# A change to a kernel

A Trainium2 kernel in raw Bass. Each change is traced through the code before it is run; then its result is given, and at the end why.

## The inputs

From the reference program:

~~~python
D_MODEL = 1024
BATCH = 1
SEQ = 512
DEPTH = 1
MIX_WIDTH = D_MODEL
CONV_WIDTH = MIX_WIDTH // 2
CONV_GROUPS = 8
CONV_K = 3
MLSTM_HEADS = 4
MLSTM_V_DIM = (MIX_WIDTH - CONV_WIDTH) // MLSTM_HEADS
MLSTM_QK_DIM = MLSTM_V_DIM // 2
CHUNK = 128
D_FF = 2816
FFN_RESIDUAL_SCALE = 0.5
EPS = 1e-6
NEG_INF = -1e30
IN_SIZES = (CONV_WIDTH, CONV_WIDTH, CONV_WIDTH,
            MLSTM_HEADS * MLSTM_QK_DIM, MLSTM_HEADS * MLSTM_QK_DIM,
            MLSTM_HEADS * MLSTM_V_DIM, MLSTM_HEADS * MLSTM_V_DIM,
            2 * MLSTM_HEADS, 2 * MLSTM_HEADS)
W_IN_COLS = sum(IN_SIZES)
N_HEADS = 16
HEAD_DIM = D_MODEL // N_HEADS
D_ATTN = N_HEADS * HEAD_DIM
BLOCK_Q = 128
SB_SCALE = HEAD_DIM ** -0.5
POOL_WINDOWS = (2, 4, 8, 16)
N_POOL_GROUPS = len(POOL_WINDOWS)
D_POOL = D_MODEL
POOL_GROUP_DIM = D_POOL // N_POOL_GROUPS
SPLITS = (D_ATTN, D_ATTN, D_ATTN, D_ATTN, D_POOL, D_POOL, D_MODEL, D_MODEL)
IN_COLS = sum(SPLITS)
_drawn_inputs = setup_inputs
def setup_inputs(seed=0):
    out = dict(first_inputs(seed))
    for name, value in second_inputs(seed + 1).items():
        if name != "x":
            out[name + "_2"] = value
    return out
def setup_inputs(seed=0):
    import zlib
    import numpy as np
    out = dict(_drawn_inputs(seed))
    spreads = {}
    factors = {'conv_b': 4.475,
     'gate_i_bias': 8.0,
     'mlstm_norm': 3.189,
     'norm_ffn2_post': 3.614,
     'norm_gain_2': 8.0,
     'b_ada_2': 8.0,
     'pool_scale_2': 8.0}
    for name, (base, spread) in spreads.items():
        noise = np.random.default_rng([zlib.crc32(name.encode()), seed]).standard_normal(out[name].shape)
        drawn = base * np.exp(spread * noise) if base else spread * noise
        out[name] = __import__('jax').numpy.asarray(drawn.astype(out[name].dtype))
    for name, factor in factors.items():
        out[name] = (out[name] * factor).astype(out[name].dtype)
    return out
~~~

## The kernel

This version passes the check below. Parts that the changes do not touch are left out, as marked.

~~~python
import concourse.bass as bass
from concourse import mybir
from contextlib import ExitStack
fp32 = mybir.dt.float32
f32r = mybir.dt.float32r
bf16 = mybir.dt.bfloat16
ALU = mybir.AluOpType
ACT = mybir.ActivationFunctionType
AX = mybir.AxisListType
P = 128
T = 512
TB = T // P
D = 1024
KD = D // P
FF = 2816
KF = FF // P
SLOT = 2048
CB = SLOT // KD
# ... lines 19 to 22 left out
DK = 64
DV = 128
CONV = 512
QO, KO, VO, OO, GO = 3 * CONV, 3 * CONV + 256, 3 * CONV + 512, 3 * CONV + 1024, 3 * CONV + 1536
PAIRS = 8
WINDOWS = (2, 4, 8, 16)
ZSCALE = 0.125
NFI = 2 * FF // CB
NFO = KF // 2
# ... lines 32 to 37 left out
S_ATT = S_F2O + NFO
S_POOL = S_ATT + 2 * PAIRS
S_FIN = S_POOL + 9
S_OUT = S_FIN + 16
# ... lines 42 to 62 left out
for _, _, during in MIXER:
    for k in sorted(during):
        for step in during[k]:
            if step[0] in ("S", "cols", "bc", "vt", "hy"):
# ... lines 67 to 84 stand in the diff
        if self.i is not None:
            at = self.i * self.per + at
        instruction.then_inc(self.sem, 1)
        self.engine.wait_ge(self.sem, at)
def program(nc, a, out):
    with ExitStack() as ctx:
        keep = ctx
        def sb(name, shape, dt=fp32, where=None):
            return (where or keep).enter_context(nc.sbuf_tensor(name, shape, dt))
# ... lines 94 to 96 left out
        ah = sb("ah", [P, KD, T], f32r)
        al = sb("al", [P, KD, T], f32r)
# ... lines 99 to 107 left out
        ident = sb("ident", [P, P])
# ... lines 109 to 162 left out
        frow, brow, crow = E[0:64, 0, 2, :], E[0:64, 0, 3, :], E[0:64, 1, 0, :]
        with ExitStack() as phase:
            gah = sb("gah", [P, KD, T], f32r, where=phase)
            gal = sb("gal", [P, KD, T], f32r, where=phase)
# ... lines 167 to 182 stand in the diff
            with ExitStack() as inner:
                zb = sb("zb", [P, KD, T], where=inner)
                uS = sb("uS", [P, 2, T], where=inner)
                p1 = sb("p1", [P, 2, T], where=inner)
            mg = sb("mg", [P, KD, T], where=phase)
            sm = sb("sm", [P, 2, T], where=phase)
            sn = sb("sn", [P, 2, T], where=phase)
        sb2, m1, p2, m2, sz = tt, tt, sq, sq, h7
        ps = ctx.enter_context(nc.psum_tensor("ps", [P, 8, T], fp32))
        raw_full = [sem(f"raw_full{i}") for i in range(2)]
        hi_done, lo_done = sem("hi_done"), sem("lo_done")
        slot_used = sem("slot_used")
# ... lines 195 to 204 left out
        rhi_done, rlo_done = sem("rhi_done"), sem("rlo_done")
# ... lines 206 to 216 left out
        q_mm, sig_done, w_done, t_mm, thi_done, tlo_done = sem("q_mm"), sem("sig_done"), sem("w_done"), sem("t_mm"), sem("thi_done"), sem("tlo_done")
        v_mm, vhi_done, vlo_done, pv_mm, ga_done, gah_done, gal_done = sem("v_mm"), sem("vhi_done"), sem("vlo_done"), sem("pv_mm"), sem("ga_done"), sem("gah_done"), sem("gal_done")
        qe_done, ke_done, ve_done, sz_done, zs_done = sem("qe_done"), sem("ke_done"), sem("ve_done"), sem("sz_done"), sem("zs_done")
        u_in, zsig, zb_done, d_done, dhi_done, dlo_done = sem("u_in"), sem("zsig"), sem("zb_done"), sem("d_done"), sem("dhi_done"), sem("dlo_done")
        pw_mm, yb_t, ybh_done, ybl_done = sem("pw_mm"), sem("yb_t"), sem("ybh_done"), sem("ybl_done")
        sm_done, m_done, mg_done = sem("sm_done"), sem("m_done"), sem("mg_done")
# ... lines 223 to 240 left out
        W1I, W1O = wview("w_ffn1_in"), wview("w_ffn1_out")
        W2I, W2O = wview("w_ffn2_in"), wview("w_ffn2_out")
        WMI, WMO = wview("w_mix_in"), wview("w_mix_out")
        WHI, WHO = wview("w_in_2"), wview("w_out_2")
# ... lines 245 to 250 stand in the diff
            for b in range(TB):
                sp.dma_start(xtok[:, b, :], a["x"][0, b * P:(b + 1) * P, :]).then_inc(x_in, 16)
            def load(n, source):
                w = raw[n % 2][:, :].rearrange("p (k c) -> p k c", k=source.shape[1])
                sp.dma_start(w, source).then_inc(raw_full[n % 2], 16)
            def load_two(n, left, right):
                w = raw[n % 2][:, :].rearrange("p (k c) -> p k c", k=KD)
# ... lines 258 to 266 stand in the diff
                with sp.Fori(0, NFO // 2) as i:
                    chunk = [sp.snap(i * 4), sp.snap(i * 4 + 2)]
                    for j in range(2):
                        sp.wait_ge(lo_done, i * 2 + (base_out + j - 1))
                        load(base_out + j, w_out[:, bass.ds(chunk[j], 2), :])
                sp.wait_ge(lo_done, base_out + NFO - 2)
                load(base_out + NFO - 1, w_out[:, 2 * (NFO - 1):2 * NFO, :])
            ffn(S_F1I, W1I, S_F1O, W1O)
            for j, (p, kind, _) in enumerate(MIXER):
                n = S_MIX + j
                sp.wait_ge(lo_done, n - 1)
# ... lines 278 to 282 left out
            for j in range(4):
                sp.wait_ge(lo_done, S_MO + j - 1)
                load(S_MO + j, WMO[:, 2 * MIX_OUT[j]:2 * MIX_OUT[j] + 2, :])
            ffn(S_F2I, W2I, S_F2O, W2O)
            with sp.Fori(0, PAIRS) as p:
                at = [sp.snap(p * P + m * D) for m in range(4)]
                for j in range(2):
                    sp.wait_ge(lo_done, p * 2 + (S_ATT + j - 1))
                    load_two(S_ATT + j, WHI[:, :, bass.ds(at[2 * j], P)], WHI[:, :, bass.ds(at[2 * j + 1], P)])
            for j, (kind, g) in enumerate(POOL_ORDER):
                sp.wait_ge(lo_done, S_POOL + j - 1)
# ... lines 294 to 298 left out
            sp.wait_ge(lo_done, S_POOL + 7)
            load(S_POOL + 8, PWV)
            with sp.Fori(1, 5) as c:
                at = [sp.snap(c * CB + (c0 - CB)) for c0 in (6 * D, 0, 7 * D, 0)]
                for j, w in enumerate((WHI, WBA, WHI, WBB)):
                    sp.wait_ge(lo_done, c * 4 + (S_FIN + j - 5))
                    load(S_FIN + j, w[:, :, bass.ds(at[j], CB)])
            for j in range(4):
                sp.wait_ge(lo_done, S_OUT + j - 1)
# ... lines 308 to 310 left out
            sp.wait_ge(ota_done, 3)
            sp.wait_ge(otv_done, 5)
            for c in half:
                sp.dma_start(view[:, :, c], outS[:, :, c]).then_inc(out_done, 16)
            sp.wait_ge(out_done, 16 * 2)
# ... lines 316 to 320 left out
        def _(pool):
            chain = Chain(pool, pool_self)
# ... lines 323 to 342 left out
            with pool.Fori(0, 3 * KD) as j:
# ... lines 344 to 348 left out
                chain.link(nc.gpsimd.tensor_tensor(ada_raw[:, 0:4, :], ada_raw[:, 0:4, :], ada_raw[:, 4:8, :], ALU.add))
                chain.link(nc.gpsimd.tensor_tensor(ada_raw[:, 0:2, :], ada_raw[:, 0:2, :], ada_raw[:, 2:4, :], ALU.add))
# ... lines 351 to 353 left out
            chain.leave(3 * KD)
            pool.wait_ge(slot_used, S_MIX)
            nc.gpsimd.memset(gh[:].bitcast(fp32), 0.0)
            nc.gpsimd.memset(ux[:, :, 0:1], 0.0)
            nc.gpsimd.memset(ux[:, :, T + 1:T + 2], 0.0)
            nc.gpsimd.memset(gl[:].bitcast(fp32), 0.0).then_inc(gpad, 1)
# ... lines 360 to 366 stand in the diff
            reader = pf_dve if what in DVE_EVAC else pf_act
            evacuated[p, what] = reader, 1 + sum(r is reader for r, _ in evacuated.values())
        R_F1, R_MO, R_F2, R_OUT = 0, NFO, NFO + 4, 2 * NFO + 4
        def whole(o, last, j):
            return (bank_done, 7 * o + j + 1) if j < 7 else (slot_used, last + 1)
# ... lines 372 to 377 left out
        def _(act):
            chain = Chain(act, act_self)
            at = 0
            for name, rows in vectors:
                act.dma_start(par_rows[at:at + rows, :], flat(a[name]).rearrange("(r p) -> r p", p=P)).then_inc(par_in, 16)
# ... lines 383 to 390 left out
            def hi(n, i=0):
                step = landed[n] - landed[n - 2] if n >= 2 else 16
                act.wait_ge(raw_full[n % 2], i * step + landed[n])
                if n >= 2:
                    act.wait_ge(slot_used, i * 2 + (n - 1))
                nc.scalar.activation(wh[n % 2][:], raw[n % 2][:], ACT.Copy).then_inc(hi_done, 1)
# ... lines 397 to 430 left out
            def ffn(f, stage, base_in, base_out):
                def unit(j, i=0):
# ... lines 433 to 476 left out
            def mixer_step(kind, *step):
# ... lines 478 to 515 left out
                elif kind == "split":
                    unit = MIX_OUT[step[0]]
# ... lines 518 to 520 left out
            for n, (p, what, during) in enumerate(MIXER):
# ... lines 522 to 533 left out
                elif what == "o":
                    nc.scalar.activation(sgo[:, 2 * p:2 * p + 2, :], ps[:, b:b + 2, :], ACT.Sigmoid).then_inc(pf_act, 1)
                elif what == "cg":
                    if p:
                        act.wait_ge(*evacuated[0, "hc"])
                    nc.scalar.activation(cgS[:], ps[:, b:b + 2, :], ACT.Copy).then_inc(pf_act, 1)
            act.wait_ge(y_done, 4)
            nc.scalar.activation(ah[:, 0:2, :], yT[:, 6:8, :], ACT.Copy).then_inc(rhi_done, 1)
            hi(S_MO + 1)
            act.wait_ge(*evacuated[1, "bg"])
            nc.scalar.activation(ah[:, 2:4, :], yT[:, 2:4, :], ACT.Copy).then_inc(rhi_done, 1)
# ... lines 545 to 556 left out
            def att_step(step, r):
                kind, h = step[0], step[1] if len(step) > 1 else 0
                if kind == "Q":
                    i = step[2]
                    idx, n = 4 * h + i, (i + 1) * P
                    act.wait_ge(q_mm, r * 8 + (idx + 1))
                    act.wait_ge(w_done, r * 8 + max(idx - 1, 0))
                    nc.scalar.activation(g1[:, idx % 2, 0:n], ps[:, 4 + idx % 2, 0:n], ACT.Sigmoid, scale=-1.0)
                    nc.scalar.activation(be[:, idx % 2, 0:n], ps[:, 4 + idx % 2, 0:n], ACT.Sigmoid).then_inc(sig_done, 1)
                elif kind == "V":
                    act.wait_ge(v_mm, r + 1)
                    act.wait_ge(pv_mm, r * 2)
                    bank = ps[:, 6, :].rearrange("p (b d) -> p b d", d=P)
                    for e in range(2):
                        last = nc.scalar.activation(vph[:, e, :, DK * e:DK * e + DK], bank[:, :, DK * e:DK * e + DK], ACT.Copy)
                    last.then_inc(vhi_done, 1)
                elif kind == "T":
                    i = step[2]
                    idx = 4 * h + i
                    act.wait_ge(t_mm, r * 8 + (idx + 1))
                    act.wait_ge(pv_mm, r * 2 + h)
                    nc.scalar.activation(wTh[:, 0:i + 1, i * P:(i + 1) * P],
                                         ps[:, 6, 0:(i + 1) * P].rearrange("p (b t) -> p b t", t=P), ACT.Copy).then_inc(thi_done, 1)
            def att_out(r):
# ... lines 581 to 609 stand in the diff
                        act.wait_ge(w_done, 8 * PAIRS)
                    else:
                        act.wait_ge(d_done, g)
                    nc.scalar.activation(uS[:], ps[:, b:b + 2, :], ACT.Copy).then_inc(u_in, 1)
                else:
                    act.wait_ge(zb_done, g)
                    nc.scalar.activation(sb2[:], ps[:, b:b + 2, :], ACT.Sigmoid).then_inc(zsig, 1)
            def pool_hi(g):
                act.wait_ge(d_done, g + 1)
                source = p1 if g in (1, 3) else p2
# ... lines 620 to 625 stand in the diff
                    att_out(PAIRS - 1)
# ... lines 627 to 641 stand in the diff
                    act.wait_ge(slot_used, c * 4 + (n + 1))
# ... lines 643 to 656 stand in the diff
            squares(7, lambda j, k: act.wait_ge(x_ready, 8 * 4 + j + 1))
            root(7)
            act.wait_ge(rstd_done, 8)
            for n in OUT_ACT:
                act.wait_ge(ot_mm, n + 1)
                k = OUT_ORDER[n]
                for b in range(TB):
                    last = nc.scalar.activation(outS[:, b, k * P:(k + 1) * P], ps[:, k, b * P:(b + 1) * P], ACT.Copy, scale=r4[:, b:b + 1])
                last.then_inc(ota_done, 1)
        @block.vector
        def _(dve):
            chain = Chain(dve, dve_self)
            def lo(n, i=0):
                dve.wait_ge(hi_done, i * 2 + (n + 1))
                nc.vector.tensor_tensor(wl[n % 2][:], raw[n % 2][:], wh[n % 2][:].bitcast(fp32), ALU.subtract).then_inc(lo_done, 1)
            def variance(stage, bank, spread=True):
# ... lines 673 to 676 left out
                if spread:
                    nc.vector.tensor_tensor(diag[:], ident[:].unsqueeze(1).to_broadcast([P, TB, P]),
                                            r4[:].unsqueeze(2).to_broadcast([P, TB, P]), ALU.mult).then_inc(diag_done, 1)
                    dve.wait_ge(rb_done, stage + 1)
            def pre_norm(stage, pre, gain, shift=False):
                variance(stage, 4)
                def scaled(j):
# ... lines 684 to 686 left out
                    nc.vector.scalar_tensor_tensor(tt[:, j % 2, :], xT[:, k, :], gain(k), ps[:, 4, :], ALU.mult, ALU.mult).then_inc(t_done, 1)
                scaled(0)
                for j, k in enumerate(ORDER):
# ... lines 690 to 692 left out
                    if shift:
                        nc.vector.scalar_tensor_tensor(al[:, k, :], tt[:, j % 2, :], mod[:, k:k + 1], ah[:, k, :].bitcast(fp32),
                                                       ALU.add, ALU.subtract).then_inc(a_ready, 1)
                    else:
                        nc.vector.tensor_tensor(al[:, k, :], tt[:, j % 2, :], ah[:, k, :].bitcast(fp32), ALU.subtract).then_inc(a_ready, 1)
            def scaled_lo(j, pre, gain):
                k = ORDER[j]
                dve.wait_ge(ah_done, 8 * pre + j + 1)
                nc.vector.scalar_tensor_tensor(al[:, k, :], xT[:, k, :], pcol(gain, k), ah[:, k, :].bitcast(fp32),
                                               ALU.mult, ALU.subtract).then_inc(a_ready, 1)
# ... lines 703 to 724 left out
            def ffn(f, stage, base_in, base_out):
                r2 = rstd[:].unsqueeze(1).to_broadcast([P, 2, T])
                def unit(j, i=0):
# ... lines 728 to 730 left out
                def pair(i, units=()):
# ... lines 732 to 738 left out
                    gate = ps[:, 6:8, :] if isinstance(i, int) and i == 0 else ps[:, 0:2, :]
# ... lines 740 to 780 left out
            def mixer_step(kind, *step):
# ... lines 782 to 815 left out
                elif kind == "mm":
# ... lines 817 to 820 left out
                    each = d4[:].unsqueeze(2).to_broadcast([P, TB, DV])
# ... lines 822 to 851 left out
                elif kind == "split":
                    unit = MIX_OUT[step[0]]
                    dve.wait_ge(rhi_done, R_MO + step[0] + 1)
                    nc.vector.tensor_tensor(yl[:, step[0], :, :], yT[:, 2 * unit:2 * unit + 2, :], yh[:, step[0], :, :].bitcast(fp32),
                                            ALU.subtract).then_inc(rlo_done, 1)
            for n, (p, what, during) in enumerate(MIXER):
# ... lines 858 to 863 left out
                if what == "hc":
                    dve.wait_ge(slot_used, S_MIX + n + 1)
                    dve.wait_ge(*evacuated[p, "cg"])
                    nc.vector.tensor_tensor(ux[:, :, 1:T + 1], cgS[:], ps[:, b:b + 2, :], ALU.mult).then_inc(pf_dve, 1)
# ... lines 868 to 876 left out
                elif what == "bg":
                    dve.wait_ge(slot_used, S_MIX + n + 1)
                    nc.vector.tensor_tensor(yT[:, 2 * p:2 * p + 2, :], ct[:], ps[:, b:b + 2, :], ALU.mult).then_inc(pf_dve, 1)
            for j in range(2):
                unit = MIX_OUT[2 + j]
                dve.wait_ge(rhi_done, R_MO + j + 3)
                nc.vector.tensor_tensor(al[:, 2 * j:2 * j + 2, :], yT[:, 2 * unit:2 * unit + 2, :], ah[:, 2 * j:2 * j + 2, :].bitcast(fp32),
                                        ALU.subtract).then_inc(rlo_done, 1)
# ... lines 885 to 888 left out
            lo(S_F2I + 1)
            ffn(1, 4, S_F2I, S_F2O)
            post_norm(5, 2, S_ATT - 1, "norm_ffn2_post", 0.5, 3)
            pre_norm(6, 3, lambda k: gmod[:, k:k + 1], shift=True)
            lo(S_ATT + 1)
            dve.wait_ge(att_init, 1)
            def att_step(step, r):
                kind, h = step[0], step[1] if len(step) > 1 else 0
                if kind == "Q":
# ... lines 898 to 907 stand in the diff
                    for e in range(2):
                        cols = slice(DK * e, DK * e + DK)
                        last = nc.vector.tensor_tensor(vpl[:, e, :, cols], bank[:, :, cols], vph[:, e, :, cols].bitcast(fp32), ALU.subtract)
                    last.then_inc(vlo_done, 1)
                elif kind == "T":
                    i = step[2]
                    idx = 4 * h + i
                    dve.wait_ge(thi_done, r * 8 + (idx + 1))
                    place = (slice(None), slice(0, i + 1), slice(i * P, (i + 1) * P))
                    nc.vector.tensor_tensor(wTl[place], ps[:, 6, 0:(i + 1) * P].rearrange("p (b t) -> p b t", t=P),
                                            wTh[place].bitcast(fp32), ALU.subtract).then_inc(tlo_done, 1)
            def att_out(r):
                one = slice(r, r + 1) if isinstance(r, int) else bass.ds(r, 1)
                dve.wait_ge(pv_mm, r * 2 + 2)
                dve.wait_ge(gah_done, r)
# ... lines 923 to 947 stand in the diff
                if g:
                    dve.wait_ge(dlo_done, g)
                w = WINDOWS[g]
                source, target, reach = uS, p1, 1
                while reach < w:
                    nc.vector.tensor_copy(target[:, :, 0:reach], source[:, :, 0:reach])
                    chain.link(nc.vector.tensor_tensor(target[:, :, reach:T], source[:, :, reach:T], source[:, :, 0:T - reach], ALU.add))
                    source, target, reach = target, (p2 if target is p1 else p1), 2 * reach
                chain.link(nc.vector.tensor_tensor(target[:, :, 0:w], source[:, :, 0:w],
                                                   invc[:, g, 0:w].unsqueeze(1).to_broadcast([P, 2, w]), ALU.mult))
                nc.vector.tensor_tensor(target[:, :, 0:w], target[:, :, 0:w], uS[:, :, 0:w], ALU.subtract)
                nc.vector.scalar_tensor_tensor(target[:, :, w:T], source[:, :, w:T], 1.0 / w, uS[:, :, w:T],
                                               ALU.mult, ALU.subtract).then_inc(d_done, 1)
                dve.wait_ge(dhi_done, g + 1)
                nc.vector.tensor_tensor(dl[:, 2 * g:2 * g + 2, :], target[:], dh[:, 2 * g:2 * g + 2, :].bitcast(fp32),
# ... lines 963 to 974 stand in the diff
                    att_out(PAIRS - 1)
# ... lines 976 to 985 stand in the diff
                else:
                    dve.wait_ge(slot_used, S_FIN)
                part = p1 if g % 2 == 0 else p2
# ... lines 989 to 991 left out
                for c in range(2):
                    last = nc.vector.scalar_tensor_tensor(part[:, c, :], ps[:, 2 * (g % 2) + c, :], pcol("pool_scale_2", 2 * g + c),
                                                          zb[:, 2 * g + c, :], ALU.mult, ALU.mult)
                last.then_inc(yb_t, 1)
                dve.wait_ge(ybh_done, g + 1)
# ... lines 997 to 1003 stand in the diff
                    nc.vector.tensor_tensor(wl[n % 2][:], raw[n % 2][:], wh[n % 2][:].bitcast(fp32), ALU.subtract).then_inc(lo_done, 1)
                    if j == 1:
                        dve.wait_ge(sm_done, c * 2 + 1)
# ... lines 1007 to 1022 stand in the diff
                k = ORDER[j]
                dve.wait_ge(x_ready, 8 * 4 + j + 1)
                if j >= 3:
                    dve.wait_ge(ot_mm, j - 2)
                target = h7[:] if k == 7 else tt[:, j % 2, :]
                nc.vector.tensor_scalar(target, xT[:, k, :], pcol("final_gain_2", k), None, ALU.mult).then_inc(t_done, 1)
            for j, k in enumerate(ORDER):
                dve.wait_ge(*whole(3, S_END - 1, j))
                nc.vector.scalar_tensor_tensor(xT[:, k, :], ps[:, k, :], mod[:, 16 + k:17 + k], xT[:, k, :], ALU.mult, ALU.add).then_inc(x_ready, 1)
# ... lines 1032 to 1035 left out
            for n in OUT_DVE:
                dve.wait_ge(ot_mm, n + 1)
                k = OUT_ORDER[n]
                nc.vector.tensor_tensor(outS[:, :, k * P:(k + 1) * P], ps[:, k, :].rearrange("p (b d) -> p b d", d=P),
                                        r4[:].unsqueeze(2).to_broadcast([P, TB, P]), ALU.mult).then_inc(otv_done, 1)
        @block.tensor
        def _(pe):
# ... lines 1043 to 1046 left out
            def in_slot(n, i, banks, moving, steps=None, ready=None, each=2):
                pe.wait_ge(lo_done, i * each + (n + 1))
                for j, k in enumerate(ORDER):
                    if steps:
                        steps(j)
                    if ready is not None:
                        pe.wait_ge(a_ready, 8 * ready + j + 1)
                    for c in range(2):
                        at = slice(k * CB + c * P, k * CB + (c + 1) * P)
                        last = three(ps[:, banks + c, :], (wh[n % 2][:, at], wl[n % 2][:, at]),
                                     (moving[0][:, k, :], moving[1][:, k, :]), j == 0, j == KD - 1)
                last.then_inc(slot_used, 1)
            def out_slot(n, i, moving, ready, first=False, blocks=range(KD), before=None):
                pe.wait_ge(lo_done, i * 2 + (n + 1))
                pe.wait_ge(rlo_done, ready)
                for kk in range(2):
                    for c in blocks:
                        if kk == 0 and before:
                            before(c)
                        at = slice(kk * D + c * P, kk * D + (c + 1) * P)
                        end = three(ps[:, c, :], (wh[n % 2][:, at], wl[n % 2][:, at]), (moving[0][:, kk, :], moving[1][:, kk, :]),
                                    first and kk == 0, False)
                end.then_inc(slot_used, 1)
            def last_slot(n, moving, ready, o, stage, before=None, whole_bank=None):
                pe.wait_ge(lo_done, n + 1)
                pe.wait_ge(rlo_done, ready)
                for j, c in enumerate(ORDER):
                    for kk in range(2):
                        at = slice(kk * D + c * P, kk * D + (c + 1) * P)
                        end = three(ps[:, c, :], (wh[n % 2][:, at], wl[n % 2][:, at]), (moving[0][:, kk, :], moving[1][:, kk, :]),
# ... lines 1077 to 1100 left out
            def ffn(f, pre, stage, base_in, base_out, o):
                def pair(i):
                    first = isinstance(i, int) and i == 0
# ... lines 1104 to 1117 left out
                def unit(j, i=0, **more):
                    out_slot(base_out + j, i, (rh[:, j % 2, :, :], rl[:, j % 2, :, :]), i * 2 + ((R_F1, R_F2)[f] + j + 1), **more)
                def free(c):
                    if c == 0:
                        pe.wait_ge(gt_done, (f + 1) * NFO)
                    if c == 2:
                        pe.wait_ge(ut_done, (f + 1) * NFO)
# ... lines 1125 to 1150 left out
            def mixer_step(kind, *step):
# ... lines 1152 to 1161 left out
                elif kind == "cols":
                    pe.wait_ge(erow_done, 1)
                    bank = use_work(kind)
                    for w, source in enumerate((crow, erow)):
                        for b in range(TB):
                            at = (w * TB + b) * 64
# ... lines 1168 to 1179 left out
                elif kind == "vt":
                    p, h = step
                    pe.wait_ge(*evacuated[p, "v"])
                    bank = use_work(kind, *step)
# ... lines 1184 to 1186 left out
                elif kind == "mm":
# ... lines 1188 to 1194 left out
                    for sums_of in ("numerator", "denominator"):
                        for j, (t, b) in enumerate(seen):
                            if sums_of == "numerator":
                                target, moving = ps[:, 6, t * P:(t + 1) * P], vS[:, h, b, :]
                            else:
                                target, moving = ps[:, 7, t:t + 1], ones[:, 0:1]
                            last = nc.tensor.matmul(target, E[:, u % 2, b, t * P:(t + 1) * P], moving, start=j == 0, stop=j == len(seen) - 1)
                    last.then_inc(u_mm, 1)
                elif kind == "hy":
                    p, h = step
                    pe.wait_ge(hn_done, 2 * p + h + 1)
                    bank = use_work(kind, *step)
# ... lines 1207 to 1216 left out
            def free(c):
                if c == 4:
                    pe.wait_ge(wk_free, len(WORK))
                    pe.wait_ge(h_done, 8)
                if c == 0:
                    pe.wait_ge(*evacuated[1, "hc"])
                if c == 2:
                    pe.wait_ge(*evacuated[1, "bg"])
            for j in range(3):
                moving = (yh[:, j, :, :], yl[:, j, :, :]) if j < 2 else (ah[:, 0:2, :], al[:, 0:2, :])
                out_slot(S_MO + j, 0, moving, R_MO + j + 1, first=j == 0, blocks=[4, 5, 6, 7, 0, 1, 2, 3], before=free if j == 0 else None)
            last_slot(S_F2I - 1, (ah[:, 2:4, :], al[:, 2:4, :]), R_MO + 4, 1, 3, lambda: pe.wait_ge(h7_done, 2))
# ... lines 1229 to 1232 left out
            spread(6, 4)
            def att_step(step, r):
                kind, h = step[0], step[1] if len(step) > 1 else 0
                if kind == "Q":
# ... lines 1237 to 1247 stand in the diff
                    pe.wait_ge(tlo_done, r * 8)
                    for b in range(TB):
                        last = nc.tensor.transpose(ps[:, 6, b * P:(b + 1) * P], v2[:, b * P:(b + 1) * P], ident[:])
                    last.then_inc(v_mm, 1)
                elif kind == "T":
                    i = step[2]
                    idx = 4 * h + i
                    pe.wait_ge(w_done, r * 8 + (idx + 1))
                    if idx == 0:
                        pe.wait_ge(vlo_done, r + 1)
# ... lines 1258 to 1264 stand in the diff
                    if h == 0:
                        pe.wait_ge(ga_done, r)
                    for b in range(TB):
                        last = three(ps[:, 7, b * P:T], (vph[:, h, b, :], vpl[:, h, b, :]), (wTh[:, b, b * P:T], wTl[:, b, b * P:T]),
                                     h == 0 and b == 0, h == 1 and b == TB - 1)
                    last.then_inc(pv_mm, 1)
            def steps_of(j, r):
                def steps(k):
                    for step in ATT_STEPS.get(8 * j + k, []):
                        att_step(step, r)
# ... lines 1275 to 1292 stand in the diff
                in_slot(S_POOL + j, 0, 2 * (j % 2), (ah, al), steps=steps_of(j, PAIRS - 1) if j < 2 else None)
            n = S_POOL + 8
            pe.wait_ge(lo_done, n + 1)
            for g in range(4):
# ... lines 1297 to 1299 left out
                else:
                    pe.wait_ge(yb_t, g - 1)
                for c in range(2):
                    for k in range(2):
                        at = slice((2 * g + k) * CB + c * P, (2 * g + k) * CB + (c + 1) * P)
# ... lines 1305 to 1325 stand in the diff
                for b in range(TB):
                    source = h7[:, b * P:(b + 1) * P] if k == 7 else tt[:, j % 2, b * P:(b + 1) * P]
                    last = nc.tensor.transpose(ps[:, k, b * P:(b + 1) * P], source, ident[:])
                last.then_inc(ot_mm, 1)
            last_slot(S_END - 1, (ah[:, 6:8, :], al[:, 6:8, :]), R_OUT + 4, 3, 7, lambda: None, lambda j: turn(j) if j else None)
# ... lines 1331 to 1346 left out
~~~

## The check

Each version is built for the chip and then run in the instruction-level simulator with its race detector on. The run must end, and the outputs must be finite and agree with the reference within bounds. A version can fail by a data race, a semaphore race, a deadlock, NaN or inf, wrong values, a read of memory that it has not written, or a refusal by the build. The simulator fills memory that was never written with NaN and refuses most reads of bytes that still belong to an earlier tile. The race detector takes semaphore waits and drains, with what follows from them, as order. Queue order serves between TensorE's matmuls and transposes, except in the row-tile case below; on another engine it does not order a compute instruction's write after an earlier compute instruction's read, whatever the distance. It also counts as data races, when nothing orders them, two engines on one PSUM bank and 32-partition quadrant, reads included; two matmuls from different row tiles of one tiling mode into one bank and quadrant; and two Pool instructions in which different Q7 cores both read or both write the same 16 partitions, the cores being counted from each operand's start partition. A wait on an engine's compute instruction covers its earlier compute instructions. Most reads of SBUF or PSUM bytes last written under another tensor's name are refused, padding included.

## Change 1, to the kernel above

~~~diff
--- before.py
+++ after.py
@@ -67,18 +67,18 @@
                 WORK[step] = len(WORK) + 1
 MIX_OUT = (0, 2, 3, 1)
 DVE_EVAC = ("hc", "bg")
-ATT_STEPS = {0: [("Q", 0, 0)], 1: [("Q", 0, 1), ("V",)], 2: [("Q", 0, 2)], 3: [("Q", 0, 3), ("T", 0, 0)],
-             4: [("T", 0, 1), ("Q", 1, 0)], 5: [("T", 0, 2), ("Q", 1, 1)], 6: [("T", 0, 3), ("Q", 1, 2)],
-             7: [("Q", 1, 3)], 8: [("PV", 0)], 9: [("T", 1, 0)], 10: [("T", 1, 1)], 11: [("T", 1, 2)],
+ATT_STEPS = {0: [("Q", 0, 0)], 1: [("V",), ("Q", 0, 1)], 2: [("Q", 0, 2)], 3: [("Q", 0, 3)],
+             4: [("T", 0, 0), ("Q", 1, 0)], 5: [("T", 0, 1), ("Q", 1, 1)], 6: [("T", 0, 2), ("Q", 1, 2)],
+             7: [("T", 0, 3), ("Q", 1, 3)], 8: [("PV", 0)], 9: [("T", 1, 0)], 10: [("T", 1, 1)], 11: [("T", 1, 2)],
              12: [("T", 1, 3)], 14: [("PV", 1)]}
 class Chain:
     def __init__(self, engine, sem):
         self.engine, self.sem, self.base, self.n, self.i, self.per = engine, sem, 0, 0, None, 0
-    def enter(self, i, per):
-        self.base, self.n, self.i, self.per = self.base + self.n, 0, i, per
-    def leave(self, times):
+    def enter(self, i, per, start=0):
+        self.base, self.n, self.i, self.per = self.base + self.n - start * per, 0, i, per
+    def leave(self, end):
         assert self.n == self.per, self.n
-        self.base, self.n, self.i = self.base + times * self.per, 0, None
+        self.base, self.n, self.i = self.base + end * self.per, 0, None
     def link(self, instruction):
         self.n += 1
         at = self.base + self.n
@@ -167,16 +167,17 @@
             with ExitStack() as inner:
                 wTh = sb("wTh", [P, TB, T], f32r, where=inner)
                 wTl = sb("wTl", [P, TB, T], f32r, where=inner)
-                Gc = sb("Gc", [P, TB, T + 1], where=inner)
-                Wt = sb("Wt", [P, 4, T], where=inner)
+                Gc = sb("Gc", [P, P * TB * (TB + 1) // 2 + TB], where=inner)
+                Wt = sb("Wt", [P, P * TB * (TB + 1) // 2], where=inner)
                 vph = sb("vph", [P, 2, TB, P], f32r, where=inner)
                 vpl = sb("vpl", [P, 2, TB, P], f32r, where=inner)
                 zs = sb("zs", [P, T], where=inner)
                 ga = sb("ga", [P, T], where=inner)
                 be = sb("be", [P, 2, T], where=inner)
                 g1 = sb("g1", [P, 2, T], where=inner)
-                q2 = sb("q2", [P, T], where=inner)
-                k2 = sb("k2", [P, T], where=inner)
+                q2 = sb("q2", [P, 2, T], f32r, where=inner)
+                k2 = sb("k2", [P, 2, T], f32r, where=inner)
+                kl = sb("kl", [P, T], f32r, where=inner)
                 v2 = sb("v2", [P, T], where=inner)
             dh = sb("dh", [P, KD, T], f32r, where=phase)
             dl = sb("dl", [P, KD, T], f32r, where=phase)
@@ -245,6 +246,11 @@
         WBA, WBB = wview("w_branch_a_2"), wview("w_branch_b_2")
         WAD = wview("w_ada_2")
         PWV = a["pool_w_2"].rearrange("o g (k p) c -> p (o g k) c", p=P)
+        def gc_at(i):
+            return i * (i + 1) // 2 * P + i
+        def wt_of(i):
+            return Wt[:, i * (i + 1) // 2 * P:(i + 1) * (i + 2) // 2 * P]
+        HALF = slice(0, DK), slice(DK, 2 * DK)
         block = ctx.enter_context(nc.Block())
         @block.sync
         def _(sp):
@@ -258,9 +264,15 @@
                 sp.dma_start(w[:, :, 0:P], left).then_inc(raw_full[n % 2], 16)
                 sp.dma_start(w[:, :, P:2 * P], right).then_inc(raw_full[n % 2], 16)
             def ffn(base_in, w_in, base_out, w_out):
-                with sp.Fori(0, NFI // 2) as i:
+                if base_in:
+                    sp.wait_ge(lo_done, base_in - 1)
+                load(base_in, w_in[:, :, 0:CB])
+                if base_in:
+                    sp.wait_ge(lo_done, base_in)
+                load(base_in + 1, w_in[:, :, FF:FF + CB])
+                with sp.Fori(1, NFI // 2) as i:
                     gate, up = sp.snap(i * CB), sp.snap(i * CB + FF)
-                    sp.wait_ge(lo_done, i * 2 + max(base_in - 1, 0))
+                    sp.wait_ge(lo_done, i * 2 + (base_in - 1))
                     load(base_in, w_in[:, :, bass.ds(gate, CB)])
                     sp.wait_ge(lo_done, i * 2 + base_in)
                     load(base_in + 1, w_in[:, :, bass.ds(up, CB)])
@@ -360,7 +372,7 @@
             pool.wait_ge(slot_used, S_ATT)
             nc.gpsimd.memset(vph[:].bitcast(fp32), 0.0)
             for i in range(TB):
-                nc.gpsimd.memset(Gc[:, i, (i + 1) * P:(i + 1) * P + 1], 1.0)
+                nc.gpsimd.memset(Gc[:, gc_at(i + 1) - 1:gc_at(i + 1)], 1.0)
             nc.gpsimd.memset(vpl[:].bitcast(fp32), 0.0).then_inc(att_init, 1)
         evacuated = {}
         for p, what, _ in MIXER:
@@ -581,29 +593,39 @@
                 act.wait_ge(ga_done, r + 1)
                 nc.scalar.activation(gah[:, bass.ds(r, 1), :] if not isinstance(r, int) else gah[:, r:r + 1, :],
                                      ga[:].unsqueeze(1), ACT.Copy).then_inc(gah_done, 1)
-            def att_slot(i, j):
-                hi(S_ATT + j + 2, i)
+            def att_read(i, j):
                 act.wait_ge(slot_used, i * 2 + (S_ATT + j + 1))
                 if j == 0:
-                    nc.scalar.activation(q2[:], ps[:, 0, :], ACT.Copy, scale=ZSCALE).then_inc(qe_done, 1)
+                    act.wait_ge(q_mm, i * 8)
+                    for e in range(2):
+                        nc.scalar.activation(q2[HALF[e], e, :], ps[HALF[e], 0, :], ACT.Copy, scale=ZSCALE)
+                        nc.scalar.activation(k2[HALF[e], e, :], ps[HALF[e], 1, :], ACT.Copy).then_inc(qe_done, 1)
+                    for e in range(2):
+                        last = nc.scalar.activation(k2[HALF[1 - e], e, :], ps[HALF[e], 1, :], ACT.Copy)
+                    last.then_inc(qe_done, 1)
                 else:
                     nc.scalar.activation(v2[:], ps[:, 2, :], ACT.Copy).then_inc(ve_done, 1)
                     act.wait_ge(zs_done, i)
                     nc.scalar.activation(sz[:], ps[:, 3, :], ACT.Sigmoid).then_inc(sz_done, 1)
-            att_slot(0, 0)
-            att_slot(0, 1)
-            with act.Fori(0, PAIRS - 1) as r:
+            def att_round(r):
                 for j in range(2):
                     for s in range(8):
+                        if s == 4:
+                            hi(S_ATT + j + 3, r)
                         for step in ATT_STEPS.get(8 * j + s, []):
                             att_step(step, r)
                     if j == 1:
                         att_out(r)
-                    att_slot(r + 1, j)
+                    att_read(r + 1, j)
+            att_read(0, 0)
+            hi(S_ATT + 2)
+            att_read(0, 1)
+            att_round(0)
+            with act.Fori(1, PAIRS - 1) as r:
+                att_round(r)
             def pool_slot(j):
                 kind, g = POOL_ORDER[j]
                 b = 2 * (j % 2)
-                hi(S_POOL + j + 2)
                 act.wait_ge(slot_used, S_POOL + j + 1)
                 if kind == "u":
                     if g == 0:
@@ -620,6 +642,8 @@
                 nc.scalar.activation(dh[:, 2 * g:2 * g + 2, :], source[:], ACT.Copy).then_inc(dhi_done, 1)
             for j in range(2):
                 for s in range(8):
+                    if s == 4:
+                        hi(S_POOL + j + 1)
                     for step in ATT_STEPS.get(8 * j + s, []):
                         att_step(step, PAIRS - 1)
                 if j == 1:
@@ -627,15 +651,21 @@
                     pool_hi(0)
                 pool_slot(j)
             for j in range(2, 8):
+                hi(S_POOL + j + 1)
                 kind, g = POOL_ORDER[j - 1]
                 if kind == "u":
                     pool_hi(g)
                 pool_slot(j)
+            hi(S_FIN)
             for g in range(4):
                 act.wait_ge(yb_t, g + 1)
                 nc.scalar.activation(dh[:, 2 * g:2 * g + 2, :], (p1 if g % 2 == 0 else p2)[:], ACT.Copy).then_inc(ybh_done, 1)
             hi(S_FIN + 1)
-            with act.Fori(0, 4) as c:
+            def out_hi(j):
+                act.wait_ge(mg_done, j + 1)
+                nc.scalar.activation(ah[:, 2 * j:2 * j + 2, :], mg[:, 2 * j:2 * j + 2, :], ACT.Copy).then_inc(rhi_done, 1)
+            def branches(c):
+                first, last = (isinstance(c, int) and c == x for x in (0, 3))
                 for j in range(4):
                     n = S_FIN + j
                     act.wait_ge(raw_full[n % 2], c * 32 + landed[n + 2])
@@ -643,14 +673,20 @@
                     nc.scalar.activation(wh[n % 2][:], raw[n % 2][:], ACT.Copy).then_inc(hi_done, 1)
                     if j == 0:
                         act.wait_ge(m_done, c * 2)
-                        nc.scalar.activation(sm[:], ps[:, 0:2, :], ACT.Sigmoid).then_inc(sm_done, 1)
+                        gate = ps[:, 4:6, :] if first else ps[:, 0:2, :]
+                        nc.scalar.activation(sm[:], gate, ACT.Sigmoid).then_inc(sm_done, 1)
                     elif j == 2:
                         act.wait_ge(ybl_done, 4)
                         act.wait_ge(m_done, c * 2)
                         nc.scalar.activation(sn[:], ps[:, 0:2, :], ACT.Sigmoid).then_inc(sm_done, 1)
-            for j in range(4):
-                act.wait_ge(mg_done, j + 1)
-                nc.scalar.activation(ah[:, 2 * j:2 * j + 2, :], mg[:, 2 * j:2 * j + 2, :], ACT.Copy).then_inc(rhi_done, 1)
+                        if last:
+                            for unit in range(3):
+                                out_hi(unit)
+            branches(0)
+            with act.Fori(1, 3) as c:
+                branches(c)
+            branches(3)
+            out_hi(3)
             for j in range(2):
                 hi(S_OUT + j + 2)
             load_root(3)
@@ -898,10 +934,11 @@
                     i = step[2]
                     idx, n = 4 * h + i, (i + 1) * P
                     dve.wait_ge(sig_done, r * 8 + (idx + 1))
-                    chain.link(nc.vector.tensor_tensor_scan(Gc[:, i, 0:n][:, ::-1], g1[:, idx % 2, 0:n][:, ::-1],
+                    at = gc_at(i)
+                    chain.link(nc.vector.tensor_tensor_scan(Gc[:, at:at + n][:, ::-1], g1[:, idx % 2, 0:n][:, ::-1],
                                                             zero1[:].to_broadcast([P, n]), 1.0, ALU.mult, ALU.add))
                     dve.wait_ge(t_mm, r * 8 + max(idx - 3, 0))
-                    nc.vector.tensor_tensor(Wt[:, idx % 4, 0:n], be[:, idx % 2, 0:n], Gc[:, i, 1:n + 1], ALU.mult).then_inc(w_done, 1)
+                    nc.vector.tensor_tensor(wt_of(i), be[:, idx % 2, 0:n], Gc[:, at + 1:at + n + 1], ALU.mult).then_inc(w_done, 1)
                 elif kind == "V":
                     dve.wait_ge(vhi_done, r + 1)
                     bank = ps[:, 6, :].rearrange("p (b d) -> p b d", d=P)
@@ -923,25 +960,36 @@
                 nc.vector.tensor_tensor(ga[:], ps[:, 7, :], zs[:], ALU.mult).then_inc(ga_done, 1)
                 dve.wait_ge(gah_done, r + 1)
                 nc.vector.tensor_tensor(gal[:, one, :], ga[:].unsqueeze(1), gah[:, one, :].bitcast(fp32), ALU.subtract).then_inc(gal_done, 1)
-            def att_slot(i, j):
-                lo(S_ATT + j + 2, i)
+            def att_read(i, j):
                 if j == 0:
-                    dve.wait_ge(slot_used, i * 2 + (S_ATT + 1))
-                    nc.vector.tensor_copy(k2[:], ps[:, 1, :]).then_inc(ke_done, 1)
+                    for e in range(2):
+                        own, other = HALF[e], HALF[1 - e]
+                        dve.wait_ge(qe_done, i * 3 + (e + 1))
+                        if e == 0:
+                            dve.wait_ge(q_mm, i * 8)
+                        nc.vector.scalar_tensor_tensor(q2[other, e, :], ps[own, 0, :], ZSCALE, q2[own, e, :].bitcast(fp32), ALU.mult, ALU.subtract)
+                        last = nc.vector.tensor_tensor(kl[own, :], ps[own, 1, :], k2[own, e, :].bitcast(fp32), ALU.subtract)
+                    last.then_inc(ke_done, 1)
                 else:
                     dve.wait_ge(sz_done, i + 1)
                     nc.vector.tensor_tensor(zs[:], sz[:], ps[:, 3, :], ALU.mult).then_inc(zs_done, 1)
-            att_slot(0, 0)
-            att_slot(0, 1)
-            with dve.Fori(0, PAIRS - 1) as r:
-                chain.enter(r, 8)
+            def att_round(r):
                 for j in range(2):
                     for s in range(8):
+                        if s == 4:
+                            lo(S_ATT + j + 3, r)
                         for step in ATT_STEPS.get(8 * j + s, []):
                             att_step(step, r)
                     if j == 1:
                         att_out(r)
-                    att_slot(r + 1, j)
+                    att_read(r + 1, j)
+            att_read(0, 0)
+            lo(S_ATT + 2)
+            att_read(0, 1)
+            att_round(0)
+            with dve.Fori(1, PAIRS - 1) as r:
+                chain.enter(r, 8, 1)
+                att_round(r)
             chain.leave(PAIRS - 1)
             def pooled(g):
                 dve.wait_ge(u_in, g + 1)
@@ -963,12 +1011,13 @@
                                         ALU.subtract).then_inc(dlo_done, 1)
             def pool_slot(j):
                 kind, g = POOL_ORDER[j]
-                lo(S_POOL + j + 2)
                 if kind == "z":
                     dve.wait_ge(zsig, g + 1)
                     nc.vector.tensor_tensor(zb[:, 2 * g:2 * g + 2, :], sb2[:], ps[:, 2 * (j % 2):2 * (j % 2) + 2, :], ALU.mult).then_inc(zb_done, 1)
             for j in range(2):
                 for s in range(8):
+                    if s == 4:
+                        lo(S_POOL + j + 1)
                     for step in ATT_STEPS.get(8 * j + s, []):
                         att_step(step, PAIRS - 1)
                 if j == 1:
@@ -976,10 +1025,12 @@
                     pooled(0)
                 pool_slot(j)
             for j in range(2, 8):
+                lo(S_POOL + j + 1)
                 kind, g = POOL_ORDER[j - 1]
                 if kind == "u":
                     pooled(g)
                 pool_slot(j)
+            lo(S_FIN)
             for g in range(4):
                 if g < 3:
                     dve.wait_ge(pw_mm, g + 1)
@@ -997,7 +1048,12 @@
                 nc.vector.tensor_tensor(dl[:, 2 * g:2 * g + 2, :], part[:], dh[:, 2 * g:2 * g + 2, :].bitcast(fp32),
                                         ALU.subtract).then_inc(ybl_done, 1)
             lo(S_FIN + 1)
-            with dve.Fori(0, 4) as c:
+            def out_lo(j):
+                dve.wait_ge(rhi_done, R_OUT + j + 1)
+                nc.vector.tensor_tensor(al[:, 2 * j:2 * j + 2, :], mg[:, 2 * j:2 * j + 2, :], ah[:, 2 * j:2 * j + 2, :].bitcast(fp32),
+                                        ALU.subtract).then_inc(rlo_done, 1)
+            def branches(c):
+                last = isinstance(c, int) and c == 3
                 for j in range(4):
                     n = S_FIN + j
                     dve.wait_ge(hi_done, c * 4 + (n + 3))
@@ -1007,16 +1063,20 @@
                         dve.wait_ge(mg_done, c)
                         dve.wait_ge(slot_used, c * 4 + (n + 1))
                         nc.vector.tensor_tensor(m1[:], sm[:], ps[:, 2:4, :], ALU.mult).then_inc(m_done, 1)
+                    elif j == 2 and last:
+                        for unit in range(3):
+                            out_lo(unit)
                     elif j == 3:
                         dve.wait_ge(sm_done, c * 2 + 2)
                         dve.wait_ge(slot_used, c * 4 + (n + 1))
                         nc.vector.tensor_tensor(m2[:], sn[:], ps[:, 2:4, :], ALU.mult).then_inc(m_done, 1)
                         dve.wait_ge(m_done, c * 2 + 2)
                         nc.vector.tensor_tensor(mg[:, bass.ds(c * 2, 2), :], m1[:], m2[:], ALU.add).then_inc(mg_done, 1)
-            for j in range(4):
-                dve.wait_ge(rhi_done, R_OUT + j + 1)
-                nc.vector.tensor_tensor(al[:, 2 * j:2 * j + 2, :], mg[:, 2 * j:2 * j + 2, :], ah[:, 2 * j:2 * j + 2, :].bitcast(fp32),
-                                        ALU.subtract).then_inc(rlo_done, 1)
+            branches(0)
+            with dve.Fori(1, 3) as c:
+                branches(c)
+            branches(3)
+            out_lo(3)
             for j in range(2):
                 lo(S_OUT + j + 2)
             def gained(j):
@@ -1237,11 +1297,12 @@
                     i = step[2]
                     idx, n = 4 * h + i, (i + 1) * P
                     if idx == 0:
-                        pe.wait_ge(qe_done, r + 1)
+                        pe.wait_ge(qe_done, r * 3 + 3)
                         pe.wait_ge(ke_done, r + 1)
                     pe.wait_ge(sig_done, r * 8 + max(idx - 1, 0))
                     bank, d = ps[:, 4 + idx % 2, :], slice(DK * h, DK * h + DK)
-                    nc.tensor.matmul(bank[:, 0:n], q2[d, i * P:n], k2[d, 0:n], start=True, stop=False)
+                    nc.tensor.matmul(bank[:, 0:n], q2[:, h, i * P:n], k2[:, h, 0:n], start=True, stop=False)
+                    nc.tensor.matmul(bank[:, 0:n], q2[d, h, i * P:n], kl[d, 0:n], start=False, stop=False)
                     nc.tensor.matmul(bank[:, i * P:n], identb[:], maskS[:], start=False, stop=True).then_inc(q_mm, 1)
                 elif kind == "V":
                     pe.wait_ge(ve_done, r + 1)
@@ -1258,7 +1319,7 @@
                     else:
                         pe.wait_ge(tlo_done, r * 8 + idx)
                     for b in range(i + 1):
-                        last = nc.tensor.transpose(ps[:, 6, b * P:(b + 1) * P], Wt[:, idx % 4, b * P:(b + 1) * P], ident[:])
+                        last = nc.tensor.transpose(ps[:, 6, b * P:(b + 1) * P], wt_of(i)[:, b * P:(b + 1) * P], ident[:])
                     last.then_inc(t_mm, 1)
                 elif kind == "PV":
                     pe.wait_ge(tlo_done, r * 8 + (4 * h + 4))
@@ -1275,18 +1336,21 @@
                 return steps
             in_slot(S_ATT, 0, 0, (ah, al), ready=3)
             in_slot(S_ATT + 1, 0, 2, (ah, al))
-            with pe.Fori(0, PAIRS - 1) as r:
-                pe.wait_ge(qe_done, r + 1)
+            def att_round(r):
+                pe.wait_ge(qe_done, r * 3 + 3)
                 pe.wait_ge(ke_done, r + 1)
                 in_slot(S_ATT + 2, r, 0, (ah, al), steps=steps_of(0, r))
                 pe.wait_ge(ve_done, r + 1)
                 pe.wait_ge(zs_done, r + 1)
                 in_slot(S_ATT + 3, r, 2, (ah, al), steps=steps_of(1, r))
+            att_round(0)
+            with pe.Fori(1, PAIRS - 1) as r:
+                att_round(r)
             pool_read = {"u": u_in, "z": zb_done}
             for j in range(8):
                 if j < 2:
-                    for s in ((qe_done, ke_done), (ve_done, zs_done))[j]:
-                        pe.wait_ge(s, PAIRS)
+                    pe.wait_ge(*((qe_done, 3 * PAIRS) if j == 0 else (ve_done, PAIRS)))
+                    pe.wait_ge((ke_done, zs_done)[j], PAIRS)
                 else:
                     kind, g = POOL_ORDER[j - 2]
                     pe.wait_ge(pool_read[kind], g + 1)
@@ -1305,21 +1369,31 @@
                         last = three(ps[:, 2 * (g % 2) + c, :], (wh[n % 2][:, at], wl[n % 2][:, at]),
                                      (dh[:, 2 * g + k, :], dl[:, 2 * g + k, :]), k == 0, k == 1)
                 last.then_inc(pw_mm if g < 3 else slot_used, 1)
-            with pe.Fori(0, 4) as c:
+            def branches(c):
+                first = isinstance(c, int) and c == 0
                 for j, moving in enumerate(((ah, al), (gah, gal), (ah, al), (dh, dl))):
                     if j % 2 == 0:
-                        pe.wait_ge(yb_t, 3)
-                        pe.wait_ge(sm_done, c * 2 + j // 2)
+                        if not first or j:
+                            pe.wait_ge(yb_t, 3)
+                            pe.wait_ge(sm_done, c * 2 + j // 2)
                     else:
                         pe.wait_ge(yb_t, 4)
                         pe.wait_ge(m_done, c * 2 + j // 2)
                         pe.wait_ge(gal_done, PAIRS)
                     if j == 3:
                         pe.wait_ge(ybl_done, 4)
-                    in_slot(S_FIN + j, c, 2 * (j % 2), moving, each=4)
-            pe.wait_ge(m_done, 8)
+                    in_slot(S_FIN + j, c, 4 if first and j == 0 else 2 * (j % 2), moving, each=4)
+            branches(0)
+            with pe.Fori(1, 4) as c:
+                branches(c)
+            def free(c):
+                if c == 0:
+                    pe.wait_ge(sm_done, 8)
+                if c == 2:
+                    pe.wait_ge(m_done, 8)
             for j in range(3):
-                out_slot(S_OUT + j, 0, (ah[:, 2 * j:2 * j + 2, :], al[:, 2 * j:2 * j + 2, :]), R_OUT + j + 1, first=j == 0)
+                out_slot(S_OUT + j, 0, (ah[:, 2 * j:2 * j + 2, :], al[:, 2 * j:2 * j + 2, :]), R_OUT + j + 1, first=j == 0,
+                         blocks=[4, 5, 6, 7, 0, 1, 2, 3], before=free if j == 0 else None)
             def turn(j):
                 k = ORDER[j]
                 pe.wait_ge(t_done, 8 * T_OF[7] + j + 1)
~~~

### Trace

1. Hunks in order.
- `ATT_STEPS`: V before Q(0,1); T(0,0..3) one step later.
- `Chain.enter` takes `start`; `chain.enter(r, 8, 1)`.
- `Gc`, `Wt` packed (1284 and 1280 columns); `q2`, `k2` become `[P, 2, T]` f32r; new `kl`.
- `gc_at`, `wt_of`, `HALF`.
- SP `ffn`: first two loads peeled.
- Pool memset of the `Gc` ones at new columns.
- ACT: `att_read` writes `q2`/`k2` from banks 0, 1; `qe_done` three times a pair; `hi` moved to s == 4; round 0 peeled.
- ACT pool and final phase: `hi` shifted, `branches`, `out_hi`, gate from banks 4:6.
- DVE: mirror of these; new `q2[other]` and `kl` writes from banks 0, 1.
- PE: Q step has three matmuls; `qe_done` counts; first gate slot in banks 4:6; `free`.

2. Chain. Peeled round 0 links 8 scans outside a loop, at base+1..base+8. `enter(r, 8, 1)` sets base' = base + 8 − 8 = base, so r=1 waits base+9..16 and r=6 base+49..56. `leave(7)` gives base+56, and 7 rounds × 8 = 56. Pool's `leave(3 * KD)` has start 0. The counts match.

3. SP peel. For `base_in = 0`, slots 0 and 1 load with no wait; i=1 waits `lo_done` ≥ 1 before slot 2 overwrites `raw[0]`, which `lo(0)` read, after `hi(0)`. For the second FFN the waits are base−1 and base, as for any slot n with n−1. Closed.

4. Packing. `gc_at` = 0, 129, 386, 771, 1284. The scan for i writes at..at+n−1: 0..127, 129..384, 386..769, 771..1282. The ones sit at 128, 385, 770, 1283. The read `at + 1:at + n + 1` ends on the one. `wt_of` = 0:128, 128:384, 384:768, 768:1280; `idx % 4` equalled i, so `t_mm ≥ r*8 + max(idx − 3, 0)` still guards the slot. Space: `Gc` −3072 B, `Wt` −3072 B, `q2`, `k2`, `kl` +2048 B each; net zero.

5. Banks in `att_read(i, 0)`. Do ACT and DVE meet on a bank and quadrant? ACT order: q2 e0 (bank 0, partitions 0–63), k2 e0 (bank 1, 0–63, `qe_done` 3i+1), q2 e1 (bank 0, 64–127), k2 e1 (bank 1, 64–127, 3i+2), then the second loop: `k2[HALF[1 - e], e, :]` from `ps[HALF[e], 1, :]`, e=0 then e=1, with 3i+3 after the last.
DVE e=0 waits `qe_done ≥ i*3 + 1`, reads `ps[0:64, 0]`, then `ps[own, 1, :]` = bank 1, partitions 0–63, for `kl`. That wait covers only ACT's first two copies. ACT's fifth copy, second loop e=0, reads `ps[0:64, 1, :]`: the same bank, quadrants 0 and 1.
Is there an order? DVE's other wait at e=0 is `q_mm ≥ i*8`; the Q matmuls of pair i−1 follow `qe_done` ≥ 3(i−1)+3 only, and for i=0 the wait is 0. ACT has no wait between its first and sixth copy, so it never waits on `ke_done`. For i=0, DVE's waits before the block (`hi_done` for `lo(S_ATT + 1)`, `att_init`) precede ACT's copies. Nothing printed orders the two reads.
For e=1: DVE waits 3i+2 and reads bank 1, partitions 64–127; ACT's sixth copy reads the same region and increments only 3i+3. A second unordered pair.
The Trainium skill, "PSUM — Partial Sum Buffer", states that a ScalarE read and a VectorE read on one bank and quadrant collide, and the check counts this as a data race. It arises at `att_read(0, 0)` and at every later pair.

6. Legality of the new operands. `nc.scalar.activation(k2[64:128, 0, :], ps[0:64, 1, :])` and the DVE write `q2[other, e, :]` from inputs at `own` move data by 64 partitions. The Trainium skill, "VectorE: DVE Perf Modes", refuses differing start partitions among SBUF inputs; here each DVE instruction has one SBUF input and one PSUM input, both at `own`, and its held model allows for an output start quadrant of its own. For a ScalarE output shifted by 64 partitions the Trainium skill does not say. The matmul `q2[d, h, ...]`, `kl[d, ...]` starts both operands at partition 64h, consistent with each other. Whether an f32r matmul with 64 rows is accepted, the Trainium skill does not say either. These stay open risks of a build refusal, not shown by any printed line.

7. Row tiles. The Q step writes bank 4 + idx%2 with K=128, then K=64, then K=128 matmuls. The only 64-row matmul into a bank per step uses row tile 64h; idx 2 (h=0) and idx 4 (h=1) share bank 4, and idx 4 waits `sig_done ≥ r*8 + 3`, which follows `q_mm` of idx 2. Ordered by that wait.

8. Coverage and value. `q2[:, e]`: own half by ACT (hi), other half by DVE (lo). `k2[:, e]`: both halves by ACT with k hi. `kl`: both halves by DVE. The sum is q_hi·k_hi + q_lo·k_hi + q_hi·k_lo. PE waits `qe_done ≥ 3r+3` and `ke_done ≥ r+1`, the latter on DVE's last instruction, covering its earlier ones. Overwrites wait `q_mm ≥ i*8` on both engines. Every byte is written under its name first.

9. Slot counts. ACT: `hi(S_ATT + 2)`, then `hi(S_ATT + j + 3, r)` for r=0..6 gives S_ATT+3..S_ATT+16 = S_POOL; then S_POOL+1..+8, `hi(S_FIN)`, `hi(S_FIN + 1)`. The sequence is gapless, and DVE mirrors it. In round r, j=0, `hi` waits `slot_used ≥ 2r + S_ATT + 2`, slot S_ATT+2r+1, finished before the round. No cycle there.

10. Reordered steps on bank 6 and cycles. V(r) on PE waits `ve_done ≥ r+1`; ACT's `att_read(r, 1)` precedes round r. T(0,0) waits `vlo_done`. PE T(0,3) at step 7 waits `w_done` 4; DVE Q(1,0) (idx 4) waits `t_mm` 1, given by T(0,0) earlier in step 4; idx 7 waits `t_mm` 4, from T(0,3) placed before Q(1,3). All three engines share the order, so each wait points backwards.

11. Final phase, briefly. Slot S_FIN writes banks 4:6, last read by ACT's attention sigmoids; PE has passed `u_in` waits that follow them. `out_hi(0..2)` runs at c=3, j=2 after `slot_used ≥ 12 + S_FIN + 3`, the last `ah` read by PE; `mg_done` 1..3 come from c ≤ 2. `out_lo` waits `rhi_done`, which follows the same wait. `free` waits `sm_done` 8 before bank 0 and `m_done` 8 before bank 2; banks 4–7 are clear by then. No fault found here.

12. Weighing. The unordered ACT and DVE reads of bank 1 in step 5 follow from printed lines alone and hold on every schedule, first at `att_read(0, 0)`. A build refusal of the partition-shifted copies or the f32r matmul would come earlier, but no printed line establishes it. The forecast is a data race on PSUM bank 1.

Verdict before the run: it fails with a data race (chance of passing: 5 in 100).

### Result

The version failed with a data race.

~~~text
PsumBankConflict: PSUM bank conflict (core 0): DVE READ(ps) and the earlier Activation READ(ps) both use PSUM bank 1, partitions 0-31, and nothing orders them: the earlier instruction is Activation instruction #367 and engine DVE is only synchronized with Activation instructions through #364.
Prior Instruction I-1176 : ACT Activation out=[dt.float32r@k2_set+65536:[[1024, 64], [1, 512]]] in=[dt.float32@ps_set+512:[[4096, 64], [1, 512]], 0, 1, 0] func=ActivationFunctionType.Copy 
Current Instruction I-2495 : DVE TensorTensor out=[dt.float32r@kl_set:[[512, 64], [1, 512]]] in=[dt.float32@ps_set+512:[[4096, 64], [1, 512]], dt.float32@k2_set:[[1024, 64], [1, 512]]] op=AluOpType.subtract 
~~~

## Why change 1 failed

Another version passed the same check. Against the failing version:

~~~diff
--- before.py
+++ after.py
@@ -598,10 +598,14 @@
                 if j == 0:
                     act.wait_ge(q_mm, i * 8)
                     for e in range(2):
-                        nc.scalar.activation(q2[HALF[e], e, :], ps[HALF[e], 0, :], ACT.Copy, scale=ZSCALE)
-                        nc.scalar.activation(k2[HALF[e], e, :], ps[HALF[e], 1, :], ACT.Copy).then_inc(qe_done, 1)
+                        last = nc.scalar.activation(k2[HALF[e], e, :], ps[HALF[e], 1, :], ACT.Copy)
+                    last.then_inc(qe_done, 1)
                     for e in range(2):
-                        last = nc.scalar.activation(k2[HALF[1 - e], e, :], ps[HALF[e], 1, :], ACT.Copy)
+                        last = nc.scalar.activation(q2[HALF[e], e, :], ps[HALF[e], 0, :], ACT.Copy, scale=ZSCALE)
+                    last.then_inc(qe_done, 1)
+                    act.wait_ge(qe_done, i * 3 + 1)
+                    for e in range(2):
+                        last = nc.scalar.activation(k2[HALF[1 - e], e, :], k2[HALF[e], e, :].bitcast(fp32), ACT.Copy)
                     last.then_inc(qe_done, 1)
                 else:
                     nc.scalar.activation(v2[:], ps[:, 2, :], ACT.Copy).then_inc(ve_done, 1)
@@ -962,13 +966,14 @@
                 nc.vector.tensor_tensor(gal[:, one, :], ga[:].unsqueeze(1), gah[:, one, :].bitcast(fp32), ALU.subtract).then_inc(gal_done, 1)
             def att_read(i, j):
                 if j == 0:
+                    dve.wait_ge(qe_done, i * 3 + 1)
+                    dve.wait_ge(q_mm, i * 8)
                     for e in range(2):
-                        own, other = HALF[e], HALF[1 - e]
-                        dve.wait_ge(qe_done, i * 3 + (e + 1))
-                        if e == 0:
-                            dve.wait_ge(q_mm, i * 8)
-                        nc.vector.scalar_tensor_tensor(q2[other, e, :], ps[own, 0, :], ZSCALE, q2[own, e, :].bitcast(fp32), ALU.mult, ALU.subtract)
-                        last = nc.vector.tensor_tensor(kl[own, :], ps[own, 1, :], k2[own, e, :].bitcast(fp32), ALU.subtract)
+                        nc.vector.tensor_tensor(kl[HALF[e], :], ps[HALF[e], 1, :], k2[HALF[e], e, :].bitcast(fp32), ALU.subtract)
+                    dve.wait_ge(qe_done, i * 3 + 2)
+                    for e in range(2):
+                        last = nc.vector.scalar_tensor_tensor(q2[HALF[1 - e], e, :], ps[HALF[e], 0, :], ZSCALE, q2[HALF[e], e, :].bitcast(fp32),
+                                                              ALU.mult, ALU.subtract)
                     last.then_inc(ke_done, 1)
                 else:
                     dve.wait_ge(sz_done, i + 1)
~~~

In `att_read(i, 0)` ScalarE reads bank 1 twice per half. Its second copy, `k2[HALF[e], e, :]` with e=0, brings `qe_done` to 3i+1; that is #364. Three copies later, #367 runs `k2[HALF[1 - e], e, :]` from `ps[HALF[e], 1, :]` with e=0. The message confirms this: output `k2_set+65536` is 64 rows of 1024, so partition 64, and input `ps_set+512` is bank 1 from partition 0.

VectorE waits for `qe_done ≥ i * 3 + (e + 1)` and, at e=0, for `q_mm ≥ i * 8`, which covers only the Q matmuls of earlier pairs. It then reads `ps[own, 1, :]` for `kl` (I-2495). Nothing orders it against #367. The kernel before the change had ScalarE on bank 0 and VectorE on bank 1.

The rule comes from the check and from the Trainium skill, "PSUM — Partial Sum Buffer": two engines on one bank and quadrant collide, two reads included. On a chip, overlapping reads give status 1004 and mostly wrong data (not run).

The repair cures it. ScalarE finishes both bank 1 reads before 3i+1 and both bank 0 reads before 3i+2, then duplicates `k2` from SBUF after `act.wait_ge(qe_done, i * 3 + 1)`. VectorE reads bank 1 after 3i+1 and bank 0 after 3i+2.

The trace in hindsight. Step 5 decided it, naming the exact pair: the fifth ScalarE copy against the `kl` subtract.

Its second pair (e=1, partitions 64–127, sixth copy) follows from the code but is not in the message; the passing version removes it too.

The doubts of step 6 are settled for the build: the failing version built and ran as far as the shifted copy #367, and the passing version keeps partition-shifted copies and the 64-row f32r matmul and passed. Their behaviour on a chip is not run.

Step 5's remark on earlier `hi_done` waits and step 11's "banks 4–7 are clear" rest partly on left-out lines.

To carry over. When a change makes ScalarE and VectorE both read one matmul result from PSUM, list every read by bank and quadrant. Check that the count the second engine waits for is posted after the first engine's last read of that region, not its first.
